# A change to a kernel

A Trainium2 kernel in raw Bass. Each change is traced through the code before it is run; then its result is given, and at the end why.

## The inputs

From the reference program:

~~~python
D_MODEL = 1024
BATCH = 1
SEQ = 512
DEPTH = 1
CONV_WIDTH = D_MODEL // 2
CONV_KERNEL = 31
N_HEADS = 8
HEAD_DIM = 64
ATT_WIDTH = N_HEADS * HEAD_DIM
N_BRANCH = 2
D_FF = -(-8 * D_MODEL // (3 * 256)) * 256
IN_COLS = 2 * CONV_WIDTH + 3 * ATT_WIDTH + N_BRANCH * D_MODEL
Q_BLOCK = 128
EPS = 1e-6
RET_HEADS = 8
RET_HEAD_DIM = 64
RET_WIDTH = RET_HEADS * RET_HEAD_DIM
RET_CHUNK = 128
MLA_HEADS = 8
MLA_NOPE_DIM = 64
MLA_ROPE_DIM = 32
MLA_V_DIM = 64
MLA_Q_RANK = 256
MLA_KV_RANK = 128
MLA_WIDTH = MLA_HEADS * MLA_V_DIM
MIX_WIDTH = RET_WIDTH + MLA_WIDTH
IN_WIDTH = 4 * RET_WIDTH + MLA_Q_RANK + MLA_KV_RANK + MLA_ROPE_DIM
D_FF_2 = 2816
CONV_WIDTH_2 = 3
ROPE_BASE = 10000.0
_drawn_inputs = setup_inputs
def setup_inputs(seed=0):
    out = dict(first_inputs(seed))
    for name, value in second_inputs(seed + 1).items():
        if name != "x":
            out[name + "_2"] = value
    return out
def setup_inputs(seed=0):
    import zlib
    import numpy as np
    out = dict(_drawn_inputs(seed))
    spreads = {}
    factors = {'pre_mix_g': 3.869,
     'post_mix_g': 3.693,
     'pre_ffn_g': 3.872,
     'post_ffn_g': 5.016,
     'conv_b': 4.258,
     'conv_ln_g': 6.907,
     'conv_ln_b': 7.653,
     'attn_norm_w_2': 3.933,
     'ret_gn_w_2': 8.0,
     'mla_q_norm_w_2': 8.0,
     'mla_kv_norm_w_2': 8.0,
     'ffn_norm_w_2': 13.995,
     'conv_b_2': 27.351,
     'final_norm_w_2': 8.355}
    for name, (base, spread) in spreads.items():
        noise = np.random.default_rng([zlib.crc32(name.encode()), seed]).standard_normal(out[name].shape)
        drawn = base * np.exp(spread * noise) if base else spread * noise
        out[name] = __import__('jax').numpy.asarray(drawn.astype(out[name].dtype))
    for name, factor in factors.items():
        out[name] = (out[name] * factor).astype(out[name].dtype)
    return out
~~~

## The kernel

This version passes the check below. Parts that the changes do not touch are left out, as marked.

~~~python
from contextlib import ExitStack
import numpy as np
import concourse.bass as bass
from concourse import mybir
F32 = mybir.dt.float32
F32R = mybir.dt.float32r
I32 = mybir.dt.int32
ACT = mybir.ActivationFunctionType
ALU = mybir.AluOpType
AX = mybir.AxisListType
P = 128
S = 512
# ... lines 13 to 17 left out
PAIRS = HEADS // 2
# ... lines 19 to 25 left out
STAGES = [
# ... lines 27 to 30 left out
    ("up_v", 2, 1), ("up_q", 4, 2), ("up_k", 2, 1), ("mix_out2", 4, 8),
# ... lines 32 to 67 left out
class Stage:
    def __init__(self, name, groups, chunks, first):
        self.name, self.n, self.kc, self.g0, self.next = name, groups, chunks, first, None
# ... lines 71 to 83 left out
def build(nc, dram, out):
    st = plan()
# ... lines 86 to 92 left out
    h_hi, h_lo = (fixed(f"h_{p}", [P, DC, S], F32R) for p in ("hi", "lo"))
# ... lines 94 to 128 left out
    h_f = [at(f"h_f{s}", 86.5 + 2 * s, [P, S]) for s in range(2)]
# ... lines 130 to 161 left out
    names = """in_const in_mats in_round in_vec in_x0 in_x1 in_lag in_pos ada_f0 ada_f1 ada_f2 ada_f3 ada_f4 ada_f5 ada_f6 ada_f7 ada_a0 ada_a1 raw_full0 raw_full1
        rounded c_act ada0_prod ada0_tree shift0_sum ada0_step scale0_sum mod0_cols mod0_done gain_first pads gain_done
        w_hi_done w_lo_done tile_done group_free
        sq_done sum_done stat_done ms_done rs_done tn_done hf_done made_hi made_lo upd_step x_even x_odd
# ... lines 166 to 176 left out
    with ExitStack() as ctx:
        sem = {n: ctx.enter_context(nc.semaphore(n)) for n in names}
# ... lines 179 to 200 left out
        def _(sp):
            sp.dma_start(small[:, :], dram["small"]).then_inc(sem["in_const"], 16)
            sp.dma_start(vec[:, :], dram["vec"]).then_inc(sem["in_vec"], 16)
            def load(stage, k, slot):
                g = stage.g0 + k
# ... lines 206 to 249 left out
            sp.wait_ge(sem["made_lo"], MADE["attn2"])
# ... lines 251 to 255 left out
            for name in ["ret_qk", "ret_val", "latent", "ret_gate", "up_v", "up_q", "up_k", "mix_out2",
# ... lines 257 to 263 left out
        def _(pe):
# ... lines 265 to 310 left out
            def weights(g):
                pe.wait_ge(sem["w_lo_done"], g + 1)
                if positive(g - 1):
                    pe.wait_ge(sem["group_free"], g - 1)
# ... lines 315 to 318 left out
            def gemm(stage, x_hi, x_lo, k0=0, rows=False, ready=None, ada=0, per=0, steps=None, beside=None):
                def group(i, s, first=False):
                    for r in range(per):
                        mod_column(ada + (2 * i + s) * per + r, r if per > 1 else s)
                    weights(stage.g0 + 2 * i + s)
# ... lines 324 to 369 left out
            def first_products(g, k):
                if k == 0:
                    weights(g)
                if g == 0:
                    pe.wait_ge(sem["made_lo"], MADE["pre_mix"] + k + 1)
                for t in range(2):
                    for n, (w, xv) in enumerate(((w_hi, h_hi), (w_lo, h_hi), (w_hi, h_lo))):
# ... lines 377 to 398 left out
            gemm(st["glu"], h_hi, h_lo, ada=0, per=1, steps=(1, 2))
            gemm(st["qk"], h_hi, h_lo, ada=4, per=2)
            gemm(st["val"], h_hi, h_lo, rows=True, ada=12, per=2)
            def head(i, s):
# ... lines 403 to 408 left out
                weights(st["gate"].g0 + n)
                tile(st["gate"], s, 0, h_hi, h_lo)
                tile(st["gate"], s, 1, h_hi, h_lo, passes=range(1))
# ... lines 412 to 421 left out
                tile(st["gate"], s, 1, h_hi, h_lo, passes=range(1, PASSES))
# ... lines 423 to 436 left out
            gemm(st["att_out"], h_hi, h_lo, k0=4, ready=("osp_lo", 0, 0), steps=(0, 1))
            stat_sum("conv_ln")
            gemm(st["att_out"], h_hi, h_lo, k0=4, steps=(1, 2))
            gemm(st["conv_out"], h_hi, h_lo, ready=("made_lo", MADE["conv"], 0))
# ... lines 441 to 443 left out
            for r, n in enumerate(FFN_PARTS):
                gemm(st[f"ffn_in{r}"], h_hi, h_lo, ready=("made_lo", MADE["pre_ffn"], 0) if r == 0 else None)
                gemm(st[f"ffn_out{r}"], mid_hi, mid_lo, ready=("mid_lo_done", 8 + PART_AT[r], 0))
            stat_sum("post_ffn")
            weights(st["ret_qk"].g0)
            first_group(st["ret_qk"], h_hi, h_lo, 0, ("made_lo", MADE["attn2"], 0))
            weights(st["ret_qk"].g0 + 1)
            tile(st["ret_qk"], 1, 0, h_hi, h_lo, passes=range(1))
            stat_sum("attn2")
            tile(st["ret_qk"], 1, 0, h_hi, h_lo, passes=range(1, PASSES))
            tile(st["ret_qk"], 1, 1, h_hi, h_lo)
            gemm(st["ret_qk"], h_hi, h_lo, steps=(1, 2))
            gemm(st["ret_val"], h_hi, h_lo, rows=True)
            for i, (stage, k) in enumerate(((st["latent"], 0), (st["latent"], 1), (st["ret_gate"], 0), (st["ret_gate"], 1))):
                for s in range(2):
                    rows, n = slice(HD * s, HD * s + HD), 2 * i + s
                    if s == 0:
                        pe.wait_ge(sem["qk_lo"], 2 * PAIRS + 2 * i + 2)
                    if n == 0:
                        pe.wait_ge(sem["ms_done"], 6)
                    scores(z, rows, rows, 0, 1, stage_hi, stage_lo, False).then_inc(sem["rz_done"], 1)
                    if s == 0:
                        weights(stage.g0 + k)
                    tile(stage, k, s, h_hi, h_lo)
                    if s == 0:
                        pe.wait_ge(sem["v_lo"], PAIRS + i + 1)
                    if n:
                        pe.wait_ge(sem["ro_evac"], n)
                    pe.wait_ge(sem["rp_lo"], n + 1)
                    values(o_ps, stage_hi, stage_lo, 2, t_hi, t_lo).then_inc(sem["ro_done"], 1)
            pe.wait_ge(sem["ro_evac"], HEADS)
            stat_chunks("c_kv")
            stat_chunks("c_q", z[:, 0:S])
            gemm(st["up_v"], lat_hi, lat_lo, k0=2, rows=True, ready=("made_lo", MADE["lat"], 0))
            for k in range(PAIRS):
                c = PAIRS - 1 - k
                if k:
                    pe.wait_ge(sem["ms_done"], 8 + k)
                mm(o_ps, block_mean[:, :], rqk[:, c, :], start=True, stop=True).then_inc(sem["gn_mean"], 1)
                weights(st["up_q"].g0 + k)
                if k == 0:
                    for c in range(2):
                        pe.wait_ge(sem["made_lo"], MADE["lat"] + 1 + c + 1)
                tile(st["up_q"], k % 2, 0, lat_hi, lat_lo)
                pe.wait_ge(sem["gn_sq"], k + 1)
# ... lines 489 to 495 stand in the diff
                    pe.wait_ge(sem["mtl"], 2 * i + s - 1)
                for t in range(QB):
                    a, w = ROW_AT[t], ROW_W[t]
                    for n, (qq, kk) in enumerate(((m_hi, m_hi), (m_hi, m_lo), (m_lo, m_hi))):
                        mm(z2[s][:, a:a + w], qq[0:96, s, t * P:(t + 1) * P], kk[0:96, 2 + s, 0:w],
                           start=(n == 0), stop=(n == 2), skip_group_check=True)
                    last = mm(z2[s][:, a + w - P:a + w], ident_r, mask_qk_r, start=False, stop=True, skip_group_check=True)
                last.then_inc(sem["mz_done"], 1)
            def mla_transpose(i, s):
                pe.wait_ge(sem["pn_done"], 2 * i + s + 1)
                for kb in range(QB):
                    for t in range(kb, QB):
                        a = BLOCK_AT[kb] + (t - kb) * P
                        last = nc.tensor.transpose(z2[s][:, a:a + P], mp[s][:, ROW_AT[t] + kb * P:ROW_AT[t] + (kb + 1) * P],
                                                   ident[:, :])
                last.then_inc(sem["mt_done"], 1)
            def mla_values(i, s):
                if s == 0:
                    pe.wait_ge(sem["mv_lo"], i + 1)
                pe.wait_ge(sem["mtl"], 2 * i + s + 1)
                values(o2[s], m_hi, m_lo, 4, r_hi[s], mt_lo[s]).then_inc(sem["mo_done"], 1)
            def mla_period(i):
                mla_scores(i, 0)
                mla_transpose(i - 1, 1)
                mla_values(i - 1, 0)
                mla_scores(i, 1)
                mla_transpose(i, 0)
# ... lines 523 to 528 stand in the diff
                mla_period(i)
            mla_transpose(PAIRS - 1, 1)
            mla_values(PAIRS - 1, 0)
            mla_values(PAIRS - 1, 1)
            pe.wait_ge(sem["mo_evac"], HEADS)
            pe.wait_ge(sem["made_lo"], MADE["gn"] + PAIRS)
            gemm(st["mix_out2"], h_hi, h_lo, ready=("mos_lo", 0, PAIRS))
            for r, n in enumerate(FFN_PARTS):
                if r == 0:
                    gemm(st["up0"], xg_hi, xg_lo, ready=("made_lo", MADE["ffn2"], 0), beside=lambda: stat_sum("ffn2"))
                else:
                    gemm(st[f"up{r}"], xg_hi, xg_lo)
                gemm(st[f"down{r}"], mid_hi, mid_lo, ready=("mid_lo_done", 8 + FC + PART_AT[r], 0))
            stat_sum("final")
        @block.scalar
        def _(act):
            A = nc.scalar.activation
            hf = [0]
            norms = [0]
            def apart(n):
                A(spare[:, n:n + 1], small[:, 0:1], ACT.Copy)
            def split_hi(stage, k, slot, half):
                g = stage.g0 + k
                act.wait_ge(raw_full[slot], 16 * (stage.g0 // 2 + half + 1))
                if positive(g - 1):
                    act.wait_ge(sem["tile_done"], 2 * g - 2)
                A(w_hi[slot][:, 0:stage.kc, :], raw[slot][:, 0:stage.kc, :], ACT.Copy).then_inc(sem["w_hi_done"], 1)
            def run(stage, evac, early=False):
                def step(i, s, final=False):
                    def ahead():
                        if early:
                            if not final:
                                split_hi(stage, 2 * i + s + 2, s, i + 1)
                            elif s == 0:
                                split_hi(stage.next, 0, 0, 0)
                        elif not (final and s):
                            split_hi(stage, 2 * i + s + 1, 1 - s, i + s)
                        elif stage.next:
                            split_hi(stage.next, 0, 0, 0)
                        return final
                    evac(i, s, 2 * i + s, ahead)
                n = stage.n // 2
                if n == 2:
                    step(0, 0)
                    step(0, 1)
                elif n > 2:
                    with act.Fori(0, n - 1) as i:
                        step(i, 0)
                        step(i, 1)
                step(n - 1, 0, True)
                step(n - 1, 1, True)
            def arrived(stage, k, t):
                act.wait_ge(sem["tile_done"], 2 * (stage.g0 + k) + t + 1)
            def free(stage, k, ins_of):
                if positive(stage.g0 + k):
                    act.wait_ge(sem["group_free"], stage.g0 + k)
                ins_of().then_inc(sem["group_free"], 1)
# ... lines 586 to 607 left out
            def made(m, dst, shift=None, func=None):
                src = t_n[m % 2]
                act.wait_ge(sem["tn_done"], normed(m))
                if func is not None:
                    if m >= 2:
                        act.wait_ge(sem["made_lo"], m - 1)
                    A(h_f[m % 2][:, :], src[:, :], func, bias=shift).then_inc(sem["hf_done"], 1)
                    hf[0] += 1
                    act.wait_ge(sem["hf_done"], hf[0])
                    src, shift = h_f[m % 2], None
                if shift is None:
                    A(dst, src[:, :], ACT.Copy).then_inc(sem["made_hi"], 1)
                else:
                    A(dst, src[:, :], ACT.Identity, bias=shift).then_inc(sem["made_hi"], 1)
# ... lines 622 to 639 left out
            for c in range(DC):
# ... lines 641 to 647 left out
                made(MADE["pre_mix"] + c, h_hi[:, c, :], mod[:, c:c + 1])
            act.wait_ge(sem["in_round"], 16)
            A(rounded[:, :, :], const_raw[:, :, :], ACT.Copy).then_inc(sem["rounded"], 1)
            def glu(i, s, k, ahead):
# ... lines 652 to 655 left out
                arrived(st["glu"], k, 1)
                if positive(k - 1):
                    act.wait_ge(sem["group_free"], k - 1)
                A(glu_sig[s][:, :], bank[2 * s + 1], ACT.Sigmoid).then_inc(sem["sig_done"], 1)
            def qk(i, s, k, ahead):
                ahead()
                arrived(st["qk"], k, 0)
                A(qkT[:, 2 * k, :], bank[2 * s], ACT.Copy)
                arrived(st["qk"], k, 1)
                free(st["qk"], k, lambda: A(qkT[:, 2 * k + 1, :], bank[2 * s + 1], ACT.Copy))
            def rows_of(stage, dst):
                def evac(i, s, k, ahead):
                    ahead()
                    cols = slice(256 * k, 256 * k + 256)
                    arrived(stage, k, 0)
                    A(dst[:, 0:2, cols], bank[2 * s].rearrange("p (b n) -> p b n", b=2), ACT.Copy)
                    arrived(stage, k, 1)
                    free(stage, k, lambda: A(dst[:, 2:4, cols], bank[2 * s + 1].rearrange("p (b n) -> p b n", b=2), ACT.Copy))
                return evac
            run(st["glu"], glu)
            run(st["qk"], qk)
            run(st["val"], rows_of(st["val"], v_rows))
# ... lines 678 to 682 left out
            def head(i, s, n, ahead):
                rows, g = slice(HD * s, HD * s + HD), st["gate"].g0 + n
# ... lines 685 to 695 left out
                arrived(st["gate"], n, 0)
# ... lines 697 to 705 left out
                arrived(st["gate"], n, 1)
# ... lines 707 to 711 left out
            act.wait_ge(sem["group_free"], st["gate"].g0)
            stage_qk(0, qkT, qkT)
            run(st["gate"], head)
            act.wait_ge(sem["o_evac"], HEADS)
            for c in range(4):
                A(h_hi[:, 4 + c, :], qkT[:, c, :], ACT.Copy).then_inc(sem["osp_hi"], 1)
            act.wait_ge(sem["mean_ps"], 1)
            A(mean[:, :], o_ps, ACT.Copy, scale=1.0 / (4 * P)).then_inc(sem["mean_done"], 1)
            def att_out(i, s, k, ahead):
                if k < 3:
                    ahead()
                if k == 0:
                    act.wait_ge(sem["group_free"], st["att_out"].g0)
# ... lines 725 to 730 left out
                else:
                    for c in range(4):
                        made(MADE["conv"] + c, h_hi[:, c, :], col("conv_ln_b", c), ACT.Silu)
                    ahead()
                    A(gates[:, 0:DC, :], gates[:, 0:DC, :], ACT.Sigmoid).then_inc(sem["gate_sig"], 1)
            run(st["att_out"], att_out)
# ... lines 737 to 742 left out
            def to_y(stage, norm=None):
                def evac(i, s, k, ahead):
                    ahead()
                    for t in range(2):
                        n = 2 * k + t
                        arrived(stage, k, t)
# ... lines 749 to 756 left out
            def squares_after(stage, norm, of):
                def evac(i, s, k, ahead):
                    ahead()
                    act.wait_ge(sem["group_free"], stage.g0 + k + 1)
                    squares(norm, of, lambda c: None, [2 * k, 2 * k + 1])
                return evac
            run(st["conv_out"], merged)
            run(st["mix_out"], to_y(st["mix_out"], "post_mix"))
# ... lines 765 to 770 left out
            for c in range(DC):
                made(MADE["pre_ffn"] + c, h_hi[:, c, :], mod[:, 3 * DC + c:3 * DC + c + 1])
            def gated(stage):
                def evac(i, s, k, ahead):
                    ahead()
                    arrived(stage, k, 0)
                    act.wait_ge(sem["group_free"], stage.g0 + k - 1)
                    A(act_a[s][:, :], bank[2 * s], ACT.Silu).then_inc(sem["mid_silu"], 1)
                    act.wait_ge(sem["group_free"], stage.g0 + k + 1)
# ... lines 780 to 782 left out
            for r in range(3):
                run(st[f"ffn_in{r}"], gated(st[f"ffn_in{r}"]))
# ... lines 785 to 788 left out
                run(st[f"ffn_out{r}"], (to_y(st["ffn_out0"]), lambda i, s, k, ahead: ahead(),
                                        squares_after(st["ffn_out2"], "post_ffn", lambda c: y[:, c, :]))[r])
            norm_rstd("post_ffn", D)
            for c in range(DC):
                squares("attn2", lambda c: x[:, c, :], x_chunk(DC // 2), [c])
                A(h_hi[:, c, :], x[:, c, :], ACT.Copy, scale=col("attn_norm_w_2", c)).then_inc(sem["made_hi"], 1)
            def rotary(i, s, k, ahead):
# ... lines 796 to 798 left out
                for t in range(2):
                    arrived(st["ret_qk"], k, t)
# ... lines 801 to 805 left out
            run(st["ret_qk"], rotary)
            def values_by_rs(i, s, k, ahead):
# ... lines 808 to 810 left out
                for b in range(QB):
                    if b % 2 == 0:
                        arrived(st["ret_val"], k, b // 2)
# ... lines 814 to 819 left out
            run(st["ret_val"], values_by_rs)
# ... lines 821 to 844 left out
            def ret_gate(k, t):
                if t:
                    act.wait_ge(sem["group_free"], st["ret_gate"].g0 + k + 1)
# ... lines 848 to 852 left out
            act.wait_ge(sem["group_free"], st["latent"].g0)
# ... lines 854 to 857 left out
                decays(n)
            run(st["latent"], ret_pair(st["latent"], 0, None))
            run(st["ret_gate"], ret_pair(st["ret_gate"], 2, ret_gate))
            act.wait_ge(sem["lat_done"], 2)
            squares("c_kv", lambda c: lat[:, 2, :], lambda c: None)
            squares("c_q", lambda c: lat[:, c, :], lambda c: None)
            norm_rstd("c_kv", P, load=False)
            act.wait_ge(sem["rs_done"], norms[0])
            norm_rstd("c_q", 2 * P, load=False, dst=rs_q, src=z[:, 0:S])
            made(MADE["lat"], lat_hi[:, 2, :])
            split_hi(st["up_v"], 1, 1, 0)
            for c in range(2):
                made(MADE["lat"] + 1 + c, lat_hi[:, c, :])
            up_v = rows_of(st["up_v"], mv_rows)
            up_v(0, 0, 0, lambda: None)
            up_v(0, 1, 1, lambda: split_hi(st["up_q"], 0, 0, 0))
            def keys(i, s, k, ahead):
                ahead()
                for t in range(2):
                    arrived(st["up_k"], k, t)
                    A(mk[0:HD, 2 * (2 * k + t), :], bank[2 * s + t][0:HD, :], ACT.Copy)
                    odd = lambda: A(mk[0:HD, 2 * (2 * k + t) + 1, :], bank[2 * s + t][HD:P, :], ACT.Copy)
                    if t == 0:
                        odd()
                    else:
                        free(st["up_k"], k, odd)
            def queries(i, s, k, ahead):
                m, c = MADE["gn"] + k, PAIRS - 1 - k
                ahead()
                act.wait_ge(sem["gn_xc"], k + 1)
                A(sq[k % 2][:, :], rqk[:, c, :], ACT.Square).then_inc(sem["gn_sq"], 1)
                if k:
                    act.wait_ge(sem["tn_done"], normed(m - 1))
                rstd(1.0, lambda: act.wait_ge(sem["gn_var"], k + 1), load=False)
                if k == PAIRS - 1:
                    split_hi(st["up_k"], 1, 1, 0)
                def high():
                    act.wait_ge(sem["gn_y"], k + 1)
                    A(h_hi[:, c, :], h_f[m % 2][:, :], ACT.Copy).then_inc(sem["made_hi"], 1)
                if k < PAIRS - 1:
                    high()
                else:
                    act.wait_ge(sem["tn_done"], normed(m))
# ... lines 901 to 911 stand in the diff
            def mla_qk(i, s):
                A(m_hi[0:96, s, :], chunk(mq, 2 * i + s, slice(0, 96)), ACT.Copy).then_inc(sem["mqk_hi"], 1)
                A(m_hi[0:HD, 2 + s, :], chunk(mk, 2 * i + s, slice(0, HD)), ACT.Copy).then_inc(sem["mqk_hi"], 1)
            def mla_v(i):
                A(pair_v(m_hi[:, 4, :]), mv_rows[:, :, bass.ds(P * i, P)], ACT.Copy).then_inc(sem["mv_hi"], 1)
            def mla_exp(i, s):
                act.wait_ge(sem["nmx_done"], 2 * i + s + 1)
                for t in range(QB):
                    a, w = ROW_AT[t], ROW_W[t]
                    last = A(mp[s][:, a:a + w], z2[s][:, a:a + w], ACT.Exp, scale=MLA_SCALE, bias=row_stat[:, s, 4 + t:5 + t],
                             accum_out=row_stat[:, s, 8 + t:9 + t])
                last.then_inc(sem["mp_done"], 1)
            def mla_high(i, s):
                act.wait_ge(sem["mt_done"], 2 * i + s + 1)
                A(r_hi[s][:, :], z2[s][:, 0:ZW], ACT.Copy).then_inc(sem["mth"], 1)
            def mla_out(i, s):
                rows = slice(HD * s, HD * s + HD)
                act.wait_ge(sem["mo_done"], 2 * i + s + 1)
                apart(s)
                A(chunk(mq, 2 * i, rows), o2[s][rows, :], ACT.Copy).then_inc(sem["mo_evac"], 1)
            def mla_period(i, first=False, final=False):
                if not first:
                    mla_high(i - 1, 1)
                mla_exp(i, 0)
                if not final:
                    mla_qk(i + 1, 0)
                if not first:
                    mla_out(i - 1, 0)
                mla_high(i, 0)
                mla_exp(i, 1)
                if not final:
                    mla_qk(i + 1, 1)
# ... lines 944 to 952 stand in the diff
                mla_period(i)
            mla_period(PAIRS - 1, final=True)
            mla_high(PAIRS - 1, 1)
            mla_out(PAIRS - 1, 0)
            mla_out(PAIRS - 1, 1)
            act.wait_ge(sem["mo_evac"], HEADS)
            for c in range(4):
                A(h_hi[:, 4 + c, :], mq[:, 2 * c, :], ACT.Copy).then_inc(sem["mos_hi"], 1)
            def squares_and_high(i, s, k, ahead):
                squares_after(st["mix_out2"], "ffn2", lambda c: x[:, c, :])(i, s, k, ahead)
                for c in (2 * k, 2 * k + 1):
                    A(xg_hi[:, c, :], x[:, c, :], ACT.Copy, scale=col("ffn_norm_w_2", c)).then_inc(sem["made_hi"], 1)
            run(st["mix_out2"], squares_and_high)
            split_hi(st["up0"], 1, 1, 0)
            norm_rstd("ffn2", D)
            def conv_gated(stage, part):
                def evac(i, s, k, ahead):
                    c0 = PART_AT[part] + k
                    chan = c0
                    act.wait_ge(sem["mid_f"], DC + c0 - 1)
                    for t, buf in ((0, up_a[s]), (1, up_b[s])):
                        if t == 0:
                            act.wait_ge(sem["up_raw"], c0 + 1)
                        else:
                            act.wait_ge(sem["group_free"], stage.g0 + k + 1)
                        A(buf[:, :], up_raw[t][s][:, :], ACT.Identity, scale=col("conv_w_2", 2 * 2 * FC + t * FC + chan),
                          bias=col("conv_b_2", t * FC + chan)).then_inc(sem["ident_done"], 1)
                    act.wait_ge(sem["silu_arg"], c0 + 1)
                    A(up_a[s][:, :], up_a[s][:, :], ACT.Silu).then_inc(sem["mid_silu"], 1)
                    ahead()
                    act.wait_ge(sem["mid_f"], DC + c0 + 1)
                    A(chunk(mid_hi, k), up_p[s][:, :], ACT.Copy
                      ).then_inc(sem["mid_hi_done"], 1)
                return evac
            for r in range(3):
                if r:
                    split_hi(st[f"up{r}"], 1, 1, 0)
                run(st[f"up{r}"], conv_gated(st[f"up{r}"], r), early=True)
                run(st[f"down{r}"], squares_after(st["down2"], "final", lambda c: x[:, c, :]) if r == 2
                    else (lambda i, s, k, ahead: ahead()))
            norm_rstd("final", D)
        @block.vector
        def _(dve):
            tt, ts, stt = nc.vector.tensor_tensor, nc.vector.tensor_scalar, nc.vector.scalar_tensor_tensor
            taps = [0]
            def less(out_lo, full, high):
                return tt(out_lo, full, high.bitcast(F32), ALU.subtract)
            def split_lo(stage, k, slot):
                dve.wait_ge(sem["w_hi_done"], stage.g0 + k + 1)
                less(w_lo[slot][:, 0:stage.kc, :], raw[slot][:, 0:stage.kc, :], w_hi[slot][:, 0:stage.kc, :]
                     ).then_inc(sem["w_lo_done"], 1)
            def run(stage, evac, early=False):
                def step(i, s, final=False):
                    def ahead():
                        if early:
                            if not final:
                                split_lo(stage, 2 * i + s + 2, s)
                            elif s == 0:
                                split_lo(stage.next, 0, 0)
                        elif not (final and s):
                            split_lo(stage, 2 * i + s + 1, 1 - s)
                        elif stage.next:
                            split_lo(stage.next, 0, 0)
                        return final
                    evac(i, s, 2 * i + s, ahead)
                n = stage.n // 2
                if n == 2:
                    step(0, 0)
                    step(0, 1)
                elif n > 2:
                    with dve.Fori(0, n - 1) as i:
                        step(i, 0)
                        step(i, 1)
                step(n - 1, 0, True)
                step(n - 1, 1, True)
            def arrived(stage, k, t):
                dve.wait_ge(sem["tile_done"], 2 * (stage.g0 + k) + t + 1)
            def free(stage, k, ins_of):
                if positive(stage.g0 + k):
                    dve.wait_ge(sem["group_free"], stage.g0 + k)
                ins_of().then_inc(sem["group_free"], 1)
            def freed(stage, k):
                dve.wait_ge(sem["group_free"], stage.g0 + k + 1)
            def normalised(m, src, g, by=rs):
                stt(t_n[m % 2][:, :], src, g, by[:, :], ALU.mult, ALU.mult).then_inc(sem["tn_done"], 1)
            def made(m0, n, src, g, dst_hi, dst_lo, shift=None, silu=False, by=rs):
                for c in range(n + 1):
                    if c < n:
                        if c >= 2:
                            dve.wait_ge(sem["made_lo"], m0 + c - 1)
                        normalised(m0 + c, src(c), g(c), by)
                    if c:
                        m = m0 + c - 1
                        dve.wait_ge(sem["made_hi"], m + 1)
                        full = (h_f if silu else t_n)[m % 2]
                        if shift:
                            last = stt(dst_lo[:, c - 1, :], full[:, :], shift(c - 1), dst_hi[:, c - 1, :].bitcast(F32), ALU.add, ALU.subtract)
                        else:
                            last = less(dst_lo[:, c - 1, :], full[:, :], dst_hi[:, c - 1, :])
                        last.then_inc(sem["made_lo"], 1)
# ... lines 1053 to 1072 left out
            def norm(c):
                if c >= 2:
                    dve.wait_ge(sem["made_lo"], c - 1)
                normalised(c, x[:, c, :], gain[:, 0, c:c + 1])
            def low(c):
                dve.wait_ge(sem["made_hi"], c + 1)
                stt(h_lo[:, c, :], t_n[c % 2][:, :], mod[:, c:c + 1], h_hi[:, c, :].bitcast(F32), ALU.add, ALU.subtract
                    ).then_inc(sem["made_lo"], 1)
# ... lines 1081 to 1093 left out
            low(0)
            norm(2)
            low(1)
            scale_sums(4)
            norm(3)
            low(2)
            scale_sums(5)
            low(3)
# ... lines 1102 to 1104 left out
            low(4)
            norm(5)
            split_lo(st["glu"], 1, 1)
            low(5)
# ... lines 1109 to 1112 left out
            low(6)
            modulate(7)
            norm(7)
            low(7)
            def glu(i, s, k, ahead):
# ... lines 1118 to 1122 left out
                arrived(st["glu"], k, 0)
# ... lines 1124 to 1148 left out
            run(st["glu"], glu)
            dve.wait_ge(sem["pads"], 1)
            dve.wait_ge(sem["group_free"], st["qk"].g0)
            run(st["qk"], conv_beside(0))
            run(st["val"], conv_beside(4))
            def stage_qk(i, before, q, k):
# ... lines 1155 to 1158 left out
                less(stage_lo[:, 1, :], chunk(k, PAIRS + i), stage_hi[:, 1, :]).then_inc(sem["qk_lo"], 1)
            def stage_v(i, before, v):
                dve.wait_ge(sem["v_hi"], before + i + 1)
                less(pair_v(stage_lo[:, 2, :]), v[:, :, bass.ds(P * i, P)], pair_v(stage_hi[:, 2, :])).then_inc(sem["v_lo"], 1)
            def head(i, s, n, ahead):
# ... lines 1164 to 1175 left out
                for j, (a, b) in enumerate(HALVES):
                    dve.wait_ge(sem["sph_done"], 2 * n + j + 1)
                    less(t_lo[:, a:b], zbuf[:, a:b], t_hi[:, a:b]).then_inc(sem["spl_done"], 1)
# ... lines 1179 to 1181 left out
                for j, (a, b) in enumerate(HALVES):
                    dve.wait_ge(sem["ah_done"], 2 * n + j + 1)
                    less(t_lo[:, a:b], zbuf[:, a:b], t_hi[:, a:b]).then_inc(sem["al_done"], 1)
# ... lines 1185 to 1187 left out
            run(st["gate"], head)
            for c in range(PAIRS):
                dve.wait_ge(sem["osp_hi"], c + 1)
                less(h_lo[:, 4 + c, :], qkT[:, c, :], h_hi[:, 4 + c, :]).then_inc(sem["osp_lo"], 1)
# ... lines 1192 to 1196 left out
            def gate_att(i, s, k, ahead):
                if k < 3:
                    ahead()
                else:
                    dve.wait_ge(sem["xc_done"], 4)
                    dve.wait_ge(sem["rs_done"], 2)
                    made(MADE["conv"], 4, convolved, lambda c: col("conv_ln_g", c), h_hi, h_lo, silu=True)
                    ahead()
                dve.wait_ge(sem["gate_sig"], 1)
                arrived(st["att_out"], k, 0)
                tt(gates[:, DC + 2 * k, :], gates[:, DC + 2 * k, :], bank[2 * s], ALU.mult)
                arrived(st["att_out"], k, 1)
                free(st["att_out"], k, lambda: tt(gates[:, DC + 2 * k + 1, :], gates[:, DC + 2 * k + 1, :], bank[2 * s + 1], ALU.mult))
            run(st["att_out"], gate_att)
# ... lines 1211 to 1216 left out
            def merged(i, s, k, ahead):
                ahead()
                dve.wait_ge(sem["gate_sig"], 2)
                for t in range(2):
                    n = 2 * k + t
                    arrived(st["conv_out"], k, t)
# ... lines 1223 to 1230 left out
                for t in range(2):
                    n = 2 * k + t
                    dve.wait_ge(sem["mid_hi_done"], n + 1)
                    less(mid_lo[:, n, :], gates[:, n, :], mid_hi[:, n, :]).then_inc(sem["mid_lo_done"], 1)
            def add_normed(first, g, low=None):
                for c in range(DC + 1):
# ... lines 1237 to 1240 left out
                    if c % 2:
                        dve.wait_ge(sem["upd_step"], first + c)
                        tt(x[:, c - 1, :], x[:, c - 1, :], t_n[0][:, :], ALU.add).then_inc(sem["x_even"], 1)
                        if low and c > 1:
                            low(c - 3)
                            low(c - 2)
                dve.wait_ge(sem["x_even"], first // 2 + DC // 2)
                dve.wait_ge(sem["x_odd"], first // 2 + DC // 2)
            run(st["conv_out"], merged)
            run(st["mix_out"], lambda i, s, k, ahead: ahead())
# ... lines 1251 to 1254 left out
            made(MADE["pre_ffn"], DC, lambda c: x[:, c, :], lambda c: gain[:, 2, c:c + 1], h_hi, h_lo,
                 lambda c: mod[:, 3 * DC + c:3 * DC + c + 1])
            def mid_low(m, k, product):
                dve.wait_ge(sem["mid_hi_done"], m + 1)
                less(chunk(mid_lo, k), product[:, :], chunk(mid_hi, k)).then_inc(sem["mid_lo_done"], 1)
            def gated(stage, part):
                def evac(i, s, k, ahead):
                    ahead()
                    dve.wait_ge(sem["mid_silu"], PART_AT[part] + k + 1)
                    arrived(stage, k, 1)
# ... lines 1265 to 1267 left out
            def add_to(dst, stage):
                def evac(i, s, k, ahead):
                    ahead()
                    arrived(stage, k, 0)
                    tt(dst[:, 2 * k, :], dst[:, 2 * k, :], bank[2 * s], ALU.add)
                    arrived(stage, k, 1)
                    free(stage, k, lambda: tt(dst[:, 2 * k + 1, :], dst[:, 2 * k + 1, :], bank[2 * s + 1], ALU.add))
                return evac
            for r in range(3):
                run(st[f"ffn_in{r}"], gated(st[f"ffn_in{r}"], r))
                run(st[f"ffn_out{r}"], add_to(y, st[f"ffn_out{r}"]) if r else (lambda i, s, k, ahead: ahead()))
            dve.wait_ge(sem["rs_done"], 5)
            def gained_low(name, gains, dst_hi, dst_lo):
                def low(c):
                    dve.wait_ge(sem["made_hi"], MADE[name] + c + 1)
                    stt(dst_lo[:, c, :], x[:, c, :], col(gains, c), dst_hi[:, c, :].bitcast(F32), ALU.mult, ALU.subtract
                        ).then_inc(sem["made_lo"], 1)
                return low
            attn2_low = gained_low("attn2", "attn_norm_w_2", h_hi, h_lo)
# ... lines 1287 to 1318 left out
            run(st["ret_qk"], rotary)
            dve.wait_ge(sem["rs_diag"], 1)
            nc.vector.reduce_sum(rs_col, pair_v(t_n[0][:, :]), AX.X).then_inc(sem["rs_col"], 1)
            run(st["ret_val"], only_ahead)
            def key_rope():
                ps = bank[2 * 1 + 1]
                arrived(st["latent"], 1, 1)
# ... lines 1326 to 1332 left out
            def beside(n):
# ... lines 1334 to 1336 left out
                arrived(stage, k, t)
# ... lines 1338 to 1343 left out
            def ret_pair(i0):
                def evac(_, slot, k, ahead):
                    i = i0 + k
                    for s in range(2):
# ... lines 1348 to 1359 left out
                        less(t_lo[:, :], rp[:, :], t_hi[:, :]).then_inc(sem["rp_lo"], 1)
# ... lines 1361 to 1365 left out
                return evac
            dve.wait_ge(sem["rp_done"], 2 * PAIRS)
            stage_qk(0, PAIRS, rqk, rqk)
            run(st["latent"], ret_pair(0))
            run(st["ret_gate"], ret_pair(2))
            dve.wait_ge(sem["rs_done"], 7)
            made(MADE["lat"], 1, lambda c: lat[:, 2, :], lambda c: col("mla_kv_norm_w_2"), lat_hi[:, 2:3], lat_lo[:, 2:3])
            split_lo(st["up_v"], 1, 1)
            dve.wait_ge(sem["rs_done"], 8)
            dve.wait_ge(sem["made_lo"], MADE["lat"] + 1)
            made(MADE["lat"] + 1, 2, lambda c: lat[:, c, :], lambda c: col("mla_q_norm_w_2", c), lat_hi, lat_lo, by=rs_q)
            split_lo(st["up_q"], 0, 0)
            dve.wait_ge(sem["ro_evac"], HEADS)
            def rotate(k):
                c, s = PAIRS - 1 - k, k % 2
                for t in range(2):
                    h = 2 * k + t
                    dve.wait_ge(sem["mq_done"], h + 1)
                    if h:
                        dve.wait_ge(sem["qrope_done"], h)
                    tt(rope_t[0][64:96, :], bank[2 * s + t][64:96, :], cos_mla[64:96, :], ALU.mult).then_inc(sem["rope_m"], 1)
                    turn = lambda: tt(rope_t[1][64:96, :], bank[2 * s + t][96:128, :], sin_mla[96:128, :], ALU.mult)
                    if t == 0:
                        turn().then_inc(sem["rope_s"], 1)
                        dve.wait_ge(sem["rope_s"], 2 * PAIRS + k + 1)
                    else:
                        free(st["up_q"], k, turn)
                        freed(st["up_q"], k)
                    dve.wait_ge(sem["rope_m"], 1 + PAIRS + h + 1)
                    tt(mq[64:96, 2 * c + t, :], rope_t[0][64:96, :], rope_t[1][64:96, :], ALU.add).then_inc(sem["qrope_done"], 1)
            def queries(i, s, k, ahead):
                m, c = MADE["gn"] + k, PAIRS - 1 - k
                dve.wait_ge(sem["gn_mean"], k + 1)
                tt(rqk[:, c, :], rqk[:, c, :], o_ps, ALU.subtract).then_inc(sem["gn_xc"], 1)
                ahead()
                if k:
                    rotate(k - 1)
                dve.wait_ge(sem["gn_xc"], k + 1)
                dve.wait_ge(sem["rs_done"], 8 + k + 1)
                normalised(m, rqk[:, c, :], col("ret_gn_w_2", c))
                if k == PAIRS - 1:
                    split_lo(st["up_k"], 1, 1)
# ... lines 1408 to 1416 stand in the diff
                less(m_lo[0:96, s, :], chunk(mq, 2 * i + s, slice(0, 96)), m_hi[0:96, s, :]).then_inc(sem["mqk_lo"], 1)
                dve.wait_ge(sem["mqk_hi"], 4 * i + 2 * s + 2)
                less(m_lo[0:HD, 2 + s, :], chunk(mk, 2 * i + s, slice(0, HD)), m_hi[0:HD, 2 + s, :]).then_inc(sem["mqk_lo"], 1)
            def mla_v(i):
                dve.wait_ge(sem["mv_hi"], i + 1)
                less(pair_v(m_lo[:, 4, :]), mv_rows[:, :, bass.ds(P * i, P)], pair_v(m_hi[:, 4, :])).then_inc(sem["mv_lo"], 1)
            def mla_max(i, s):
                n = 2 * i + s
                dve.wait_ge(sem["mz_done"], n + 1)
                for t in range(QB):
                    a, w = ROW_AT[t], ROW_W[t]
                    last = nc.vector.reduce_max(row_stat[:, s, t:t + 1], z2[s][:, a:a + w], AX.X)
                last.then_inc(sem["mx_done"], 1)
                dve.wait_ge(sem["mx_done"], n + 1)
                ts(row_stat[:, s, 4:8], row_stat[:, s, 0:4], -MLA_SCALE, None, ALU.mult).then_inc(sem["nmx_done"], 1)
            def mla_norm(i, s):
                n = 2 * i + s
                dve.wait_ge(sem["mp_done"], n + 1)
                nc.vector.reciprocal(row_stat[:, s, 12:16], row_stat[:, s, 8:12]).then_inc(sem["rcp_done"], 1)
                dve.wait_ge(sem["rcp_done"], n + 1)
                for t in range(QB):
                    a, w = ROW_AT[t], ROW_W[t]
                    last = ts(mp[s][:, a:a + w], mp[s][:, a:a + w], row_stat[:, s, 12 + t:13 + t], None, ALU.mult)
                last.then_inc(sem["pn_done"], 1)
            def mla_low(i, s):
                dve.wait_ge(sem["mth"], 2 * i + s + 1)
                less(mt_lo[s][:, :], z2[s][:, 0:ZW], r_hi[s][:, :]).then_inc(sem["mtl"], 1)
            def mla_period(i, first=False, final=False):
                mla_max(i, 0)
                if not first:
                    mla_low(i - 1, 1)
                mla_norm(i, 0)
                if not final:
                    mla_qk(i + 1, 0)
                mla_max(i, 1)
                mla_low(i, 0)
                mla_norm(i, 1)
                if not final:
                    mla_qk(i + 1, 1)
                mla_v(i)
            for s in range(2):
# ... lines 1458 to 1463 stand in the diff
                mla_period(i)
            mla_period(PAIRS - 1, final=True)
            mla_low(PAIRS - 1, 1)
            for c in range(PAIRS):
                dve.wait_ge(sem["mos_hi"], c + 1)
                less(h_lo[:, 4 + c, :], mq[:, 2 * c, :], h_hi[:, 4 + c, :]).then_inc(sem["mos_lo"], 1)
            ffn2_low = gained_low("ffn2", "ffn_norm_w_2", xg_hi, xg_lo)
            def add_and_split(i, s, k, ahead):
                add_to(x, st["mix_out2"])(i, s, k, ahead)
                for c in (2 * k, 2 * k + 1):
                    ffn2_low(c)
            run(st["mix_out2"], add_and_split)
            split_lo(st["up0"], 1, 1)
            dve.wait_ge(sem["rs_done"], 13)
            def conv_gated(stage, part):
                def evac(i, s, k, ahead):
                    c0 = PART_AT[part] + k
                    for t in range(2):
                        arrived(stage, k, t)
                        by_rs = lambda: tt(up_raw[t][s][:, :], bank[2 * s + t], rs[:, :], ALU.mult)
                        if t == 0:
                            by_rs().then_inc(sem["up_raw"], 1)
                        else:
                            free(stage, k, by_rs)
                    for t, buf in ((0, up_a[s]), (1, up_b[s])):
                        tap = lambda back: stt(buf[:, back:], up_raw[t][s][:, 0:S - back],
                                               col("conv_w_2", ((2 - back) * 2 + t) * FC + c0), buf[:, back:], ALU.mult, ALU.add)
                        dve.wait_ge(sem["ident_done"], 2 * c0 + t + 1)
                        tap(1).then_inc(sem["conv2"], 1)
                        dve.wait_ge(sem["conv2"], 2 * c0 + t + 1)
                        tap(2).then_inc(sem["silu_arg" if t == 0 else "up_arg"], 1)
                    dve.wait_ge(sem["up_arg"], c0 + 1)
                    dve.wait_ge(sem["mid_silu"], FC + c0 + 1)
                    tt(up_p[s][:, :], up_a[s][:, :], up_b[s][:, :], ALU.mult).then_inc(sem["mid_f"], 1)
                    ahead()
                    mid_low(DC + FC + c0, k, up_p[s])
                return evac
            for r in range(3):
                if r:
                    split_lo(st[f"up{r}"], 1, 1)
                run(st[f"up{r}"], conv_gated(st[f"up{r}"], r), early=True)
                run(st[f"down{r}"], add_to(x, st[f"down{r}"]))
# ... lines 1506 to 1600 left out
def stage_weights(a):
# ... lines 1602 to 1607 left out
    out = {"glu": halves(w_in[:, 0:1024], 512, 0, 4), "qk": w_in[:, 1024:2048], "val": w_in[:, 2048:2560], "gate": w_in[:, 2560:],
# ... lines 1609 to 1611 left out
           "up_v": w_ukv[:, :, 64:].reshape(P, -1), "up_k": w_ukv[:, :, :64].reshape(P, -1),
           "up_q": np.concatenate([w_uq, w_uq[:, :, 80:96], w_uq[:, :, 64:80]], axis=2).reshape(256, PAIRS, -1)[:, ::-1].reshape(256, -1), "mix_out2": a["w_out_2"][0]}
# ... lines 1614 to 1640 left out
~~~

## The check

Each version is built for the chip and then run in the instruction-level simulator with its race detector on. The run must end, and the outputs must be finite and agree with the reference within bounds. A version can fail by a data race, a semaphore race, a deadlock, NaN or inf, wrong values, a read of memory that it has not written, or a refusal by the build. The simulator fills memory that was never written with NaN and refuses most reads of bytes that still belong to an earlier tile.

## Change 1, to the kernel above

~~~diff
--- before.py
+++ after.py
@@ -489,7 +489,6 @@
                 mm(o_ps, block_mean[:, :], sq[k % 2][:, :], start=True, stop=True).then_inc(sem["gn_var"], 1)
                 tile(st["up_q"], k % 2, 1, lat_hi, lat_lo)
             gemm(st["up_k"], lat_hi, lat_lo, k0=2)
-            pe.wait_ge(sem["group_free"], st["mix_out2"].g0)
             def mla_scores(i, s):
                 pe.wait_ge(sem["mqk_lo"], 4 * i + 2 * s + 2)
                 if positive(2 * i + s - 1):
@@ -523,6 +522,8 @@
                 mla_values(i - 1, 1)
             for s in range(2):
                 pe.wait_ge(sem["kst_lo"], s + 1)
+                if s:
+                    pe.wait_ge(sem["group_free"], st["mix_out2"].g0)
                 mla_scores(0, s)
             mla_transpose(0, 0)
             with pe.Fori(1, PAIRS) as i:
@@ -901,11 +902,10 @@
                 for t in range(2):
                     arrived(st["up_q"], k, t)
                     A(mq[0:HD, 2 * c + t, :], bank[2 * s + t][0:HD, :], ACT.Copy).then_inc(sem["mq_done"], 1)
-                if k == PAIRS - 1:
-                    high()
-            run(st["up_q"], queries)
-            for k in range(2):
-                keys(0, k, k, lambda: None)
+                return high
+            last_high = []
+            run(st["up_q"], lambda i, s, k, ahead: last_high.append(queries(i, s, k, ahead)))
+            keys(0, 0, 0, lambda: None)
             act.wait_ge(sem["kpe_done"], 1)
             act.wait_ge(sem["group_free"], st["mix_out2"].g0)
             act.wait_ge(sem["qrope_done"], HEADS)
@@ -944,9 +944,13 @@
                 if not first:
                     mla_out(i - 1, 1)
                 mla_v(i)
+            arrived(st["up_k"], 1, 1)
             for s in range(2):
                 A(m_hi[64:96, 2 + s, :], kpe[64:96, :], ACT.Copy).then_inc(sem["kst_hi"], 1)
                 mla_qk(0, s)
+                if s == 0:
+                    keys(0, 1, 1, lambda: None)
+                    last_high[-1]()
             mla_period(0, first=True)
             split_hi(st["mix_out2"], 0, 0, 0)
             with act.Fori(1, PAIRS - 1) as i:
@@ -1408,9 +1412,14 @@
                     rotate(k)
                 dve.wait_ge(sem["tn_done"], normed(m))
                 tt(h_f[m % 2][:, :], t_n[m % 2][:, :], rgate[:, c, :], ALU.mult).then_inc(sem["gn_y"], 1)
-                dve.wait_ge(sem["made_hi"], m + 1)
-                less(h_lo[:, c, :], h_f[m % 2][:, :], h_hi[:, c, :]).then_inc(sem["made_lo"], 1)
-            run(st["up_q"], queries)
+                def low():
+                    dve.wait_ge(sem["made_hi"], m + 1)
+                    less(h_lo[:, c, :], h_f[m % 2][:, :], h_hi[:, c, :]).then_inc(sem["made_lo"], 1)
+                if k < PAIRS - 1:
+                    low()
+                return low
+            last_low = []
+            run(st["up_q"], lambda i, s, k, ahead: last_low.append(queries(i, s, k, ahead)))
             dve.wait_ge(sem["qrope_done"], HEADS)
             def mla_qk(i, s):
                 dve.wait_ge(sem["mqk_hi"], 4 * i + 2 * s + 1)
@@ -1458,6 +1467,8 @@
                 dve.wait_ge(sem["kst_hi"], s + 1)
                 less(m_lo[64:96, 2 + s, :], kpe[64:96, :], m_hi[64:96, 2 + s, :]).then_inc(sem["kst_lo"], 1)
                 mla_qk(0, s)
+                if s == 0:
+                    last_low[-1]()
             mla_period(0, first=True)
             split_lo(st["mix_out2"], 0, 0)
             with dve.Fori(1, PAIRS - 1) as i:
~~~

### Trace

1. The hunks in order.
 - PE, after `gemm(st["up_k"], ...)`: drops `pe.wait_ge(sem["group_free"], st["mix_out2"].g0)`.
 - PE, first scores loop: the same wait returns under `if s:`, so only before `mla_scores(0, 1)`. It touches z2[0], z2[1] and the gemm banks.
 - Scalar `queries`: the last `high()` (k=3, h_hi chunk c=0, `made_hi`) is returned and stored in `last_high`. `keys(0, 0, 0)` stays here and `keys(0, 1, 1)` leaves.
 - Scalar, before `mla_period(0)`: adds `arrived(st["up_k"], 1, 1)`. Inside the loop, after `mla_qk(0, 0)`, it adds `keys(0, 1, 1)` and `last_high[-1]()`.
 - Vector `queries`: the two low lines become `low()`, called at once for k<3 and returned for k=3.
 - Vector loop: `last_low[-1]()` after `mla_qk(0, 0)`.

2. Numbers for `group_free`. The stage table lists `("up_v", 2, 1), ("up_q", 4, 2), ("up_k", 2, 1), ("mix_out2", 4, 8)`, with fields name, groups, chunks. Let G be up_k's g0. Then up_k has groups G and G+1, and mix_out2's g0 is G+2. The line that fills g0 is left out, but the users agree: `tile_done` is waited at `2 * (stage.g0 + k) + t + 1`, two tiles per group, and `weights(g)` waits `group_free` at g-1 before group g reuses a slot pair. `free(stage, k, ...)` waits `group_free` >= g0+k and then adds 1. So `group_free` counts one per freed group, and reaching G+2 means both up_k groups are freed.

3. Who frees up_k's groups? On the scalar engine, `keys` calls `free(st["up_k"], k, odd)` at t=1. On the vector engine, the printed code for up_k has only `split_lo(st["up_k"], 1, 1)`, with no free. Vector's frees nearby are `free(st["up_q"], k, turn)` in `rotate`, four of them, bringing the count to G. So `keys(0, 0, 0)` brings it to G+1 and `keys(0, 1, 1)` to G+2. The next possible increment is mix_out2's first free, which itself waits for G+2.

4. Scalar order after the change, read across the third hunk with its context lines:
 - `run(st["up_q"], ...)`, four queries;
 - `keys(0, 0, 0, lambda: None)`: count becomes G+1;
 - `act.wait_ge(sem["kpe_done"], 1)`;
 - `act.wait_ge(sem["group_free"], st["mix_out2"].g0)`: an unmarked context line, so it stays, and needs G+2;
 - `act.wait_ge(sem["qrope_done"], HEADS)`;
 - later `arrived(st["up_k"], 1, 1)`, then the loop whose s=0 trip calls `keys(0, 1, 1, ...)`.
Does the wait for G+2 have a source ahead of it? Before the change both keys calls ran first and gave G+2. Now the second one sits behind the wait on the same engine. The Trainium skill's architecture page states that each engine has its own instruction stream and program counter, and the PSUM page that the ScalarE queue is strict FIFO, so the later `keys` cannot pass the wait.

5. Could another increment fill in? A surplus of one would be needed. The printed frees are one per group, each gated by `group_free` >= its own index, and PE's `weights(g)` relies on exact counting for slot reuse. Stages before this one with left-out evacuations, such as glu and ret_val, are followed by waits such as `dve.wait_ge(sem["group_free"], st["qk"].g0)` and `act.wait_ge(sem["group_free"], st["latent"].g0)`, consistent with one per group. No printed line supplies an extra one. Scalar stays at G+1 < G+2 for good.

6. Effect on the others. Scalar never reaches the first `kst_hi` increment. Vector finishes its queries, passes `qrope_done` >= 8 and stops at `dve.wait_ge(sem["kst_hi"], s + 1)` with s=0. PE finishes both up_k groups: `weights(G+1)` needs `group_free` >= G, which the last `rotate` gives. It then stops at `pe.wait_ge(sem["kst_lo"], s + 1)`. These three compute engines are parked on one another.

7. Does any changed access run before that stop and fault first? For the deferred high and low with k=3, the scalar branch is
`act.wait_ge(sem["tn_done"], normed(m))`, then the two `mq` copies and the return, with `high` not run. On vector `gn_y` is still incremented for k=3, and `low` for k=3 is not run. The reads of h_f and t_n for k<3 are ordered as before, since `high()` and `low()` run at once there. Nothing in these trips waits on the k=3 `made_hi` or `made_lo`. The vector queue passes straight from `gn_y` to the `qrope_done` wait, whose eight increments come from `rotate(0..3)`, all issued already. This part closes.

8. Python side: up_q has n = 4 // 2 = 2, so `run` takes `step(0, 0)`, `step(0, 1)` and then two final steps, with no Fori. The lists gather four closures, and `[-1]` is k=3. The lambdas return None from append, which `step` ignores. No new operand form appears, so nothing here gives the build a reason to refuse.

9. The remaining place is PE's s=0 scores, now free of the group wait while up_k's group 1 may still be in the gemm banks. Does z2[0] overlap `bank[2]` or `bank[3]`? The layout is left out, so this cannot be settled from the printed lines. The scalar wait of step 4 would anyway keep `kst_lo` at 0, so these matmuls are never issued.

10. Ranking: the self-wait on `group_free` is certain on every schedule and comes before any of the reordered PSUM or SBUF accesses. The bank question of step 9 is unreached. The forecast is a hang: scalar waits for a free that only its own later `keys(0, 1, 1)` can give.

Verdict before the run: it deadlocks (chance of passing: 3 in 100).

### Result

The version deadlocked.

~~~text
DeadlockException: Deadlock detected!
simulate(): machine quiescent with 17 timeline(s) still parked — deadlock:
  core 0 I-10657: parked on SemWait { wait: SyncWait { sync_type: semaphore, id: 136, ant_name: Some("sq_done"), wait_mode: sem_ge_imm, wait_value: Some(48), wait_reg: None }, receive_overhead_ns: 8 }
  core 0 I-10772: parked on SemWait { wait: SyncWait { sync_type: semaphore, id: 133, ant_name: Some("w_lo_done"), wait_mode: sem_ge_reg, wait_value: None, wait_reg: Some("SP_tmp_717") }, receive_overhead_ns: 0 }
  core 0 I-4358: parked on SemWait { wait: SyncWait { sync_type: semaphore, id: 220, ant_name: Some("kst_lo"), wait_mode: sem_ge_imm, wait_value: Some(1), wait_reg: None }, receive_overhead_ns: 12 }
  core 0 I-7087: parked on SemWait { wait: SyncWait { sync_type: semaphore, id: 135, ant_name: Some("group_free"), wait_mode: sem_ge_imm, wait_value: Some(82), wait_reg: None }, receive_overhead_ns: 4 }
  core 0 I-9457: parked on SemWait { wait: SyncWait { sync_type: semaphore, id: 219, ant_name: Some("kst_hi"), wait_mode: sem_ge_imm, wait_value: Some(1), wait_reg: None }, receive_overhead_ns: 7 }
[cut]
~~~

## Trying a fix

Step 4 found it: I-7087 is the scalar wait, whose 82 is `st["mix_out2"].g0`, above deferred `keys(0, 1, 1)`. Lower it to 81, which `keys(0, 0, 0)` gives and heads 0 to 3 need; wait for 82 after the deferred call, before later `mk` reads.

~~~diff
--- before.py
+++ after.py
@@ -908,5 +908,5 @@
             keys(0, 0, 0, lambda: None)
             act.wait_ge(sem["kpe_done"], 1)
-            act.wait_ge(sem["group_free"], st["mix_out2"].g0)
+            act.wait_ge(sem["group_free"], st["mix_out2"].g0 - 1)
             act.wait_ge(sem["qrope_done"], HEADS)
             def mla_qk(i, s):
@@ -952,4 +952,5 @@
                     keys(0, 1, 1, lambda: None)
                     last_high[-1]()
+                    act.wait_ge(sem["group_free"], st["mix_out2"].g0)
             mla_period(0, first=True)
             split_hi(st["mix_out2"], 0, 0, 0)
~~~

The first wait is met by `keys(0, 0, 0)`, so `kst_hi`, `kst_lo` and both `mla_qk(0, 0)` calls can proceed; the full count follows from `keys(0, 1, 1)` and releases PE's second scores. `arrived` still guards the projection inputs. The main risk lies in the left-out layout: `z2[0]` might share `bank[2]` or `bank[3]`, or `m_hi` might cover `h_f`, whose last reads now come later. A pass is likely, not certain. Chance of passing: 72 in 100.

The patched version failed with a data race.

~~~text
RaceCondition: Single-core race (core 0)
WRITE(mk_146) without proper synchronization with prior op READ(rgate_129) which is DVE instruction #678, but this WRITE is only synchronized with DVE instructions through #677.
Prior Instruction I-9455 : DVE TensorTensor wait:S[tn_done]>=27 out=[dt.float32@h_f0_94_set:[[512, 128], [1, 512]]] in=[dt.float32@t_n0_92_set:[[512, 128], [1, 512]], dt.float32@rgate_129_set:[[2048, 128], [1, 512]]] op=AluOpType.mult  update:S[gn_y]++1
Current Instruction I-7092 : ACT Activation wait:S[tile_done]>=163 out=[dt.float32@mk_146_set+2048:[[4096, 64], [1, 512]]] in=[dt.float32@psum_set+1024:[[4096, 64], [1, 512]], 0, 1, 0] func=ActivationFunctionType.Copy 
~~~

### A second try, on top of the first

The first fault is gone, since scalar now reaches the deferred `keys(0, 1, 1)`, and a race it hid shows. I-7092, waiting for `tile_done` 163 = 2 * 81 + 1, is that call's first copy. It writes `mk` at 2048, head 4 of 512 columns, over bytes that prior I-9455 reads as `rgate` chunk 0. That read is the k=3 multiply, as c = PAIRS - 1 - k = 0, and raises `gn_y` to 4. Scalar is ordered with DVE only through #677. The wait for 4 sits inside `last_high[-1]()`, which the change put after the call; before the change `high()` preceded both `keys` calls. One repair is to put that wait ahead of the writes. Swapping the two calls does it without a new semaphore or wait and keeps both deferred.

~~~diff
--- before.py
+++ after.py
@@ -950,6 +950,6 @@
                 mla_qk(0, s)
                 if s == 0:
+                    last_high[-1]()
                     keys(0, 1, 1, lambda: None)
-                    last_high[-1]()
                     act.wait_ge(sem["group_free"], st["mix_out2"].g0)
             mla_period(0, first=True)
~~~

The closure waits for `gn_y` 4, so the `rgate` read has ended before `keys(0, 1, 1)` writes `mk`. Vector raises that count before its `kst_hi` wait, so no new cycle forms, and the wait for the full `group_free` still follows the key copies. The late `low()` was unordered against these `mk` writes before the change too. What remains is the PSUM layout: PE's first scores could meet the banks that the key copies read. Chance of passing: 80 in 100.

The patched version passed the check.

The run confirms that both faults are gone under this schedule; the patched version was not run on a chip. It cures them and keeps both calls deferred. It gives up the change's order of `keys(0, 1, 1)` before `last_high[-1]()`, and its full wait precedes `mla_qk(0, 1)`, which reads only head 1 of `mk` and could do without it. Neither new wait was tested alone. The doubts about `z2[0]` and `m_hi` rested on left-out lines.

## Why change 1 failed

A queue cannot meet its own wait with a later instruction: the Trainium skill's PSUM page calls ScalarE's queue strict FIFO, and the code puts up_k's only frees in `keys`. Before the change both `keys` calls stood ahead of the wait, so it was always met. A chip would hang too (not run).

The second fault has its own rule: a write over bytes that another engine still reads must be ordered after that read. `keys` has no wait of its own for the reads of `rgate`, and `arrived` follows only PE's tiles. What protected the copies was the k=3 `high()`, issued earlier on the scalar queue with its wait on `gn_y`. Moving `high()` behind `keys` took that order away. The engines run apart, so the overwrite is possible on a chip as well (not run).

The trace in hindsight. Steps 4 and 5 decided the deadlock, and they hold. The closing phrase of step 6, "parked on one another", is loose: PE waits on vector, vector on scalar, and scalar on its own queue. Step 5 leaned on left-out evacuations for one free per group; the hang settles that no surplus free came. Step 7 looked only at what runs before the stop, so the order of `keys(0, 1, 1, ...)` and the deferred `high()` went unexamined; the race was there. Step 10 is wrong that the self-wait comes before any reordered SBUF access: `keys(0, 0, 0)` writes `mk` ahead of that wait, and the k=3 `high()` with its wait on `gn_y` no longer precedes it. The last patch leaves that order, and the check found no fault in it. Step 9's doubt about `z2[0]` against the up_k banks rested on the left-out layout. The deadlock does not answer it, but the patched version keeps PE's wait under `if s:`, and the check found no fault there.

To carry over. When a block that increments a semaphore is moved later on an engine's queue, look at every wait on that semaphore that stays between its old and new place, unmarked context lines included, and count whether it can still be met. Do the same for a wait between the two places whose increment comes from another engine that itself needs the moved one. Then look at the waits inside the moved blocks, and ask which later writes relied on them.
